# A change to a kernel

A Trainium2 kernel in raw Bass. Each change is traced through the code before it is run; then its result is given, and at the end why.

## The inputs

From the reference program:

~~~python
D_MODEL = 1024
BATCH = 1
SEQ = 256
DEPTH = 2
N_META = 16
GRID_W = 64
GLA_HEADS = 4
GLA_DK = 64
GLA_DV = 128
GLA_KEY = GLA_HEADS * GLA_DK
GLA_VAL = GLA_HEADS * GLA_DV
GLA_RANK = 16
GLA_TAU = 16.0
CHUNK = 64
ATT_HEADS = 8
ATT_KV_HEADS = 2
HEAD_DIM = 64
ATT_Q = ATT_HEADS * HEAD_DIM
ATT_KV = ATT_KV_HEADS * HEAD_DIM
Q_BLOCK = 128
ROPE_THETA = 10000.0
D_FF = 2816
EPS = 1e-6
IN_SIZES = (GLA_KEY, GLA_KEY, GLA_VAL, GLA_VAL, GLA_RANK, GLA_RANK,
            ATT_Q, ATT_KV, ATT_KV, D_MODEL, D_MODEL)
D_IN = sum(IN_SIZES)
SPLIT_POINTS = tuple(int(s) for s in np.cumsum(IN_SIZES)[:-1])
POOL_WINDOWS = (2, 4, 8, 16)
N_POOL_GROUPS = len(POOL_WINDOWS)
POOL_GROUP_DIM = D_MODEL // 8
POOL_DIM = N_POOL_GROUPS * POOL_GROUP_DIM
N_HEADS = D_MODEL // 128
QK_NOPE = 64
QK_ROPE = 32
V_DIM = 64
Q_LORA = 384
KV_LORA = 256
ATTN_DIM = N_HEADS * V_DIM
D_FF_2 = 4 * D_MODEL
N_MOD = 6
IN_SPLITS = (POOL_DIM, Q_LORA, KV_LORA, QK_ROPE, D_MODEL, D_MODEL)
def setup_inputs(seed=0):
    out = dict(first_inputs(seed))
    for name, value in second_inputs(seed + 1).items():
        if name != "x":
            out[name + "_2"] = value
    return out
def setup_inputs(seed=0):
    import zlib
    import numpy as np
    out = dict(_drawn_inputs(seed))
    spreads = {}
    factors = {'gla_b2': 3.128,
     'gla_gn': 6.023,
     'q_norm': 8.0,
     'k_norm': 8.0,
     'b_merge': 8.0,
     'final_norm': 2.754,
     'ln1_g_2': 8.0,
     'ln2_g_2': 4.576,
     'b_ada_2': 2.669,
     'q_norm_g_2': 8.0,
     'kv_norm_g_2': 8.0,
     'pool_scale_2': 8.0,
     'final_g_2': 2.82}
    for name, (base, spread) in spreads.items():
        noise = np.random.default_rng([zlib.crc32(name.encode()), seed]).standard_normal(out[name].shape)
        drawn = base * np.exp(spread * noise) if base else spread * noise
        out[name] = __import__('jax').numpy.asarray(drawn.astype(out[name].dtype))
    for name, factor in factors.items():
        out[name] = (out[name] * factor).astype(out[name].dtype)
    return out
~~~

## The kernel

This version passes the check below. Parts that the changes do not touch are left out, as marked.

~~~python
from collections import namedtuple
from contextlib import ExitStack
import numpy as np
import concourse.bass as bass
from concourse import mybir
F32 = mybir.dt.float32
F32R = mybir.dt.float32r
I32 = mybir.dt.int32
ACT = mybir.ActivationFunctionType
ALU = mybir.AluOpType
AX = mybir.AxisListType.X
P = 128
L = 2
D = 1024
KD = D // P
META = 16
SEQ = 256
T = META + SEQ
N = SEQ
# ... lines 20 to 24 left out
GLA_H, GLA_DK, GLA_DV, CHUNK = 4, 64, 128, 64
TILES = [(0, META), (META, P), (META + P, P)]
CHUNKS = [(0, 0, META)] + [(1 + i // 2, 64 * (i % 2), CHUNK) for i in range(4)]
# ... lines 28 to 56 left out
TA, TB, TN = slice(0, T), slice(META, T), slice(0, N)
# ... lines 58 to 64 left out
def stream(x, kk, cols):
    if isinstance(x, Lying):
        past = x.at + x.turn * (kk % 2)
        return x.tile[:, kk, cols.start + past:cols.stop + past]
    return x[:, kk, cols]
# ... lines 70 to 75 left out
def streams(c, stage):
    hi, lo = {"h": (c.h_hi, c.h_lo), "a": (c.a_hi, c.a_lo), "b": (c.b_hi, c.b_lo), "y": (c.y_hi, c.y_lo)}.get(stage[0], (c.xn_hi, c.xn_lo))
# ... lines 78 to 81 left out
def weight_stream():
    blocks, units, first, at = [], [], {}, 0
    def block(widths):
# ... lines 85 to 91 left out
    def ffn(l, f):
        first["gu", l, f] = len(units)
        for _ in range(2 * FG):
            block([1024, 1024])
        first["dn", l, f] = len(units)
        for _ in range(8):
            block([1408, 1408])
    for l in range(L):
        ffn(l, 0)
        first["mix", l] = len(units)
        for _ in range(MIX1):
            block([1024, 1024])
        ffn(l, 1)
    for l in range(L):
        first["mix2", l] = len(units)
        for widths in M2_UNITS:
            block(widths)
        first["ff1", l] = len(units)
        for _ in range(16):
            block([1024, 1024])
        first["ff2", l] = len(units)
        for _ in range(16):
            block([1024, 1024])
# ... lines 115 to 121 stand in the diff
    "cleared", "pooled", "last_scaled",
]
class Marks:
    def __init__(self, nc, ctx, known):
        self.sem = {n: ctx.enter_context(nc.semaphore(n)) for n in SEMAPHORES}
        self.count = dict.fromkeys(SEMAPHORES, 0)
        self.known, self.value = known, {}
    def up(self, name, key=None, by=1):
        self.count[name] += by
        if key is not None:
            assert (name, key) not in self.value, (name, key)
            self.value[name, key] = self.count[name]
        return self.sem[name], by
    def at(self, name, key):
        return self.sem[name], self.known[name, key] if self.known else 1
    def newest(self, name):
        assert self.count[name] > 0, name
        return self.sem[name], self.count[name]
class Chip:
    def __init__(self, nc, ctx, args):
        self.nc, self.arg = nc, args
        self.bank = [ctx.enter_context(nc.psum_tensor(f"bank{i}", [P, 512], F32)) for i in range(8)]
# ... lines 144 to 157 left out
        self.full, self.gate = sb("full", [P, 2, T]), sb("gate", [P, 2, T])
        self.raw = [sb("raw_a", [P, RAW_W]), sb("raw_b", [P, RAW_W])]
        self.all_hi = sb("w_hi", [P, 4, UNIT_W], F32R, 256, 192)
        self.vb = nc.alloc_sbuf_tensor_at("vb", [P, 3, P], F32, offset=place - 4 * 3 * P)
        self.lt = nc.alloc_sbuf_tensor_at("lt", [P, 3, P], F32, offset=place - 4 * (UNIT_W + 3 * P))
        self.all_lo = sb("w_lo", [P, 4, UNIT_W], F32R, 256, 192)
        self.w_hi, self.w_lo = ([a[:, u, :] for u in range(4)] for a in (self.all_hi, self.all_lo))
# ... lines 165 to 170 left out
        self.v1, self.bada, self.half = sb("v1", [P, V1_ALL]), sb("bada", [P, L, 48]), sb("half", [P, 20])
# ... lines 172 to 176 left out
        self.c_rows, self.ada_raw = sb("c_rows", [P, D]), sb("ada_raw", [P, 2 * D])
# ... lines 178 to 244 left out
    return at if at in (4, 5) else (2, 3, 0, 1)[at - 6] if 5 < at < 10 else at % 4 if at < 22 else (at + 1) % 4
def gate_of(at):
    return at - 10 if at < 12 else at - 14 if at < 22 else at - 15
def f_of(c, n, cols=TN):
    return (c.full, c.gate)[n // 2 % 2][:, n % 2, cols]
def weights_of(c, u):
    w = UNITS[u][2]
    if u in (4, 5):
        return c.early[u - 4]
    return c.w_hi[u % 4][:, 0:w], c.w_lo[u % 4][:, 0:w]
def raw_of(c, u):
# ... lines 256 to 267 stand in the diff
    return (c.full, c.gate, c.sq_pair, c.gate)[i]
def both_ways(c, j):
    return (c.full, c.gate)[j][:, 0, :]
def finish(chains, place):
    for _, end, chain in chains:
        if end == place:
            for _ in chain:
                pass
def step(chains, place):
    for begin, _, chain in chains:
        if place >= begin:
            next(chain, None)
def sync_program(c, k):
    sp, arg = c.nc.sync, c.arg
    ada_after, vectors_after = {}, {}
    for l in range(L):
        for f in range(2):
            b = UNITS[FIRST["gu", l, f]][0]
            ada_after[b + 3 if l or f else b + 4] = (l, f, 0)
            for j in range(1, FG):
                ada_after[b + 2 * j + 5] = (l, f, j)
            ada_after[b + 26] = (l, f, FG)
        if l + 1 < L:
            vectors_after[UNITS[FIRST["dn", l, 1]][0] + 1] = l + 1
    def load(n):
        col, first, count = BLOCKS[n]
        w = sum(UNITS[first + i][2] for i in range(count))
# ... lines 295 to 302 stand in the diff
        elif (l, f) == (0, 0):
            sp.wait_ge(k.sem["w_lo"], BLOCKS[2][1] + BLOCKS[2][2])
        else:
            sp.wait_ge(*k.at("sum_mm", ("ffn", l, f)))
        if j == 0 and (f or l == 0):
            sp.dma_start(c.c_rows[:, :], arg["c_rows"]).then_inc(*k.up("c_in", (l, f), by=16))
        at = (f * 12 + j) * 2 * D
        sp.dma_start(c.ada_raw[:, :], arg["ada_w"][l, :, at:at + 2 * D]).then_inc(*k.up("ada_in", (l, f, j), by=16))
    def load_vectors1(l):
        if l:
            sp.wait_ge(*k.at("x_lo", ("g", "ffn", l - 1, 1, KD - 1)))
            sp.dma_start(c.v1[:, :], arg["vec1"][l]).then_inc(*k.up("vec_in", (1, l), by=16))
# ... lines 315 to 335 stand in the diff
            sp.dma_start(c.cst[:, 0:C_FIRST], arg["const"][:, 0:C_FIRST]).then_inc(*k.up("ones_in", 0, by=16))
        if n == 3:
            load_small()
        if n == 8:
            sp.dma_start(c.cst[:, C_FIRST:], arg["const"][:, C_FIRST:]).then_inc(*k.up("table_in", by=16))
            sp.dma_start(c.msk[:, :, :], arg["masks"].rearrange("p (d t) -> p d t", d=2)).then_inc(*k.up("table_in", by=16))
            sp.dma_start(c.v2[:, :, :], arg["vec2"].rearrange("l p n -> p l n")).then_inc(*k.up("table_in", "all", by=16))
# ... lines 343 to 346 left out
    sp.wait_ge(*k.at("scaled", ("final", 0)))
    sp.dma_start(arg["out"][:, 0:2, :], c.xg[:, 0:2, :]).then_inc(*k.up("out_done", by=16))
    sp.wait_ge(*k.at("last_scaled", "final"))
    sp.dma_start(arg["out"][:, 6:8, :], c.xg[:, 6:8, :]).then_inc(*k.up("out_done", "sp", by=16))
    sp.wait_ge(*k.at("out_done", "sp"))
    sp.wait_ge(*k.at("out_done_act", "act"))
def gpsimd_program(c, k):
# ... lines 354 to 357 left out
    pool.wait_ge(*k.at("fn_v", ("xg", KD - 1)))
# ... lines 359 to 361 left out
def tensor_program(c, k):
    pe, bank, cst = c.nc.tensor, c.bank, c.cst
    free = [[] for _ in range(8)]
    def take(b):
        for name, key in free[b]:
# ... lines 367 to 369 left out
        pe.matmul(o, wh, xh, start=start, stop=False)
        pe.matmul(o, wl, xh, start=False, stop=False)
        return pe.matmul(o, wh, xl, start=False, stop=stop)
    def weights(u):
        pe.wait_ge(k.sem["w_lo"], u + 1)
        return weights_of(c, u)
# ... lines 376 to 378 left out
    def tile(u, b, cols, xh, xl, k_tiles=KD, rows=P):
        take(b)
        wh, wl = weights(u)
        for kk in range(k_tiles):
            s = slice(kk * rows, (kk + 1) * rows)
            m = product(bank[b][0:rows, cols], wh[:, s], wl[:, s], stream(xh, kk, cols), stream(xl, kk, cols), kk == 0, kk == k_tiles - 1)
        end_unit(u, m)
    def first_units(xh, xl, stage):
        for b in range(4):
            take(b)
# ... lines 389 to 405 stand in the diff
        take(b0)
        take(b0 + 1)
        wa, wb = weights(u), weights(u + 1)
        for kk in range(KD):
            pe.wait_ge(*k.at("x_hi", (*stage, kk)))
            s = slice(kk * P, (kk + 1) * P)
            for b, (wh, wl) in enumerate((wa, wb)):
                o = bank[b0 + b][:, cols]
                pe.matmul(o, wh[:, s], stream(xh, kk, cols), start=kk == 0, stop=False)
                pe.matmul(o, wl[:, s], stream(xh, kk, cols), start=False, stop=False)
                if b == 0:
                    pe.wait_ge(*k.at("x_lo", (*stage, kk)))
                m = pe.matmul(o, wh[:, s], stream(xl, kk, cols), start=False, stop=kk == KD - 1)
                if kk == KD - 1:
# ... lines 420 to 440 left out
    def half_tiles(u, bs, cols, xh, xl, ready=()):
# ... lines 442 to 461 left out
    def norm_sum(b, cols, key):
        n = cols.stop - cols.start
        take(b)
        pe.wait_ge(*k.at("sums", (key if key != ("ln1", 0) else "fn", KD - 1)))
        if key == ("ffn", 0, 0):
            pe.wait_ge(*k.at("ones_in", 0))
# ... lines 468 to 471 left out
    def ffn(l, f):
        u, stage, cols = FIRST["gu", l, f], ("ffn", l, f), LIVE[l] if f else TA
        to, (hh, hl) = packed(cols), streams(c, ("h", l, f))
# ... lines 475 to 482 left out
        for g in range(4):
            for half in range(2):
                for j in range(2):
# ... lines 486 to 489 left out
                    if g == 0 and j == 0:
                        pe.wait_ge(*k.at("x_lo", ("h", l, f, FG - 2 + half, 1)))
# ... lines 492 to 498 left out
    def log_gates(l):
        take(4)
        pe.wait_ge(*k.at("x_lo", ("lr", l)))
        xh, xl = streams(c, ("mix", l))
        for kk in range(KD):
# ... lines 504 to 516 left out
    def gla(l):
        pe.wait_ge(*k.at("gla_v", ("la", l, 2)))
        for d in range(2):
            for p in range(2):
# ... lines 521 to 537 left out
                for s, ch in enumerate(ORDER[d][:SUMS[l][d]]):
                    t, po, _ = CHUNKS[ch]
# ... lines 540 to 685 left out
    def mixer(l):
        u0, stage, live = FIRST["mix", l], ("mix", l), LIVE[l]
        leading_units(u0, TA, TA, stage)
        chains = [(3, 6, log_gates(l)), (7, 34, gla(l)), (8, 38, attention(l))]
        for u in range(50):
# ... lines 691 to 709 left out
            elif u < 42:
# ... lines 711 to 714 left out
                xh, xl = streams(c, ("b" if branch_b else "a", l))
# ... lines 716 to 729 left out
    def ff(l):
        u, stage = FIRST["ff1", l], ("ff", l)
# ... lines 732 to 739 left out
        for g in range(4):
            for half in range(2):
                for part in range(2):
                    for j in range(2):
# ... lines 744 to 747 left out
                        if g == 0 and part == 0 and j == 0:
                            pe.wait_ge(*k.at("x_lo", ("f", l, 16 * half + 15)))
# ... lines 750 to 756 left out
    def latent_sum(l, name, squares):
        pe.wait_ge(*k.at("sums", (name, l)))
# ... lines 759 to 847 left out
    def mixer2(l):
        u0, stage = FIRST["mix2", l], ("ln1", l)
# ... lines 850 to 855 left out
        for at in range(47):
# ... lines 857 to 878 left out
            elif at < 39:
# ... lines 880 to 882 left out
                elif at < 35:
# ... lines 884 to 888 left out
            else:
                b = (at - 39) % 4
                if at == 39:
                    tiles_as_ready(u, 0, TN, c.y2_hi, c.y2_lo, ("y2", l))
                elif at > 40:
                    tile(u, b, TN, c.y2_hi, c.y2_lo)
                free[b] = [("tile_v", ("res2", l, at - 39))]
# ... lines 896 to 902 stand in the diff
        if l == 0:
            pe.wait_ge(*k.at("table_in", "all"))
        mixer(l)
        ffn(l, 1)
    for l in range(L):
        mixer2(l)
        ff(l)
    take(7)
    pe.wait_ge(*k.at("sums", ("final", KD - 2)))
    pe.matmul(bank[7][:, TN], c.ones, c.sumsq[:, TB], start=True, stop=False)
    pe.wait_ge(*k.at("square_a", ("final", KD - 1)))
    pe.matmul(bank[7][:, TN], c.ones, c.sq2[:, TN], start=False, stop=True).then_inc(*k.up("sum_mm", "final"))
def scalar_program(c, k):
    nc, bank, cst = c.nc, c.bank, c.cst
    act = nc.scalar
    def load_table(table_set):
        act.add_instruction(mybir.InstLoadActFuncSet(name=nc.get_next_instruction_name(), act_func_set_id=table_set))
    def split_hi(u):
# ... lines 921 to 928 stand in the diff
        assert k.count["w_hi"] == u + 1
    def inverse_root(dst, src, scale, line, key):
        act.activation(dst, src, ACT.Ln, bias=c.eps, scale=scale).then_inc(*k.up(line))
        act.wait_ge(*k.newest(line))
        act.activation(dst, dst, ACT.Exp, scale=-0.5).then_inc(*k.up(line, key))
    def root_of_mean(b, cols, key):
        act.wait_ge(*k.at("sum_mm", key))
        inverse_root(c.rstd[:, cols], bank[b][:, 0:cols.stop - cols.start], 1.0 / D, "rstd", key)
    def square(m, cols, key):
        if m > 2:
            act.wait_ge(*k.at("sums", (key, m - 2)))
        dst = (c.sq, c.sq2)[m % 2][:, 0:cols.stop - cols.start] if m else c.sumsq[:, cols]
        act.activation(dst, c.x[:, m, cols], ACT.Square).then_inc(*k.up("square_a", (key, m)))
    def before_norm(stage, kk, gain, cols, to):
        hi = stream(streams(c, stage)[0], kk, to)
        act.activation(hi, c.x[:, kk, cols], ACT.Copy, scale=gain[:, kk:kk + 1]).then_inc(*k.up("x_hi", ("g", *stage, kk)))
    def normalised(stage, cols, to, held):
# ... lines 946 to 948 left out
        for kk in range(KD):
            f, hi = c.full[:, kk % 2, 0:to.stop - to.start], stream(streams(c, stage)[0], kk, to)
# ... lines 951 to 953 left out
            else:
                act.wait_ge(k.sem["unit_done"], held)
            act.activation(hi, f, ACT.Copy).then_inc(*k.up("x_hi", (*stage, kk)))
            if kk == 4:
                split_hi(held + 2)
    def norm_scale(stage, held):
# ... lines 960 to 963 left out
        else:
            root_of_mean(7, LIVE[stage[1]] if stage[0] == "ffn" and stage[2] else TA if stage[0] == "ffn" else TB, stage)
    def two_norms(stage):
        act.wait_ge(*k.at("sum_mm", stage))
        inverse_root(c.rstd2[:, :], bank[7][:, 0:N], 1.0 / D, "rstd", "fn")
        act.wait_ge(*k.at("fn_v", "sum"))
        inverse_root(c.rstd[:, TB], c.sumsq2[:, :], 1.0 / D, "rstd", stage)
    def shift_column(l, first):
        act.wait_ge(*k.at("mod_v", ("gain", l)))
        hi = streams(c, ("ff" if first else "ln1", l))[0]
        for i, part in enumerate((1.0, 0.5)):
# ... lines 975 to 997 stand in the diff
    def ffn(l, f, after):
        u, stage, cols = FIRST["gu", l, f], ("ffn", l, f), LIVE[l] if f else TA
        to = packed(cols)
        norm_scale(stage, u + 2)
        load_table(SILU_SET)
        for i in range(FG):
            for b in range(4):
# ... lines 1005 to 1010 left out
                else:
                    act.wait_ge(*k.at("gated", (l, f, i, j)))
                    act.activation(stream(streams(c, ("h", l, f))[0], 2 * i + j, to), c.full[:, j, to], ACT.Copy).then_inc(*k.up("x_hi", ("h", l, f, i, j)))
                u += 1
            if i == 0 and (f or l == 0):
                act.wait_ge(*k.at("c_in", (l, f)))
                act.activation(c.c_rows[:, :], c.c_rows[:, :], ACT.Silu).then_inc(*k.up("c_act", (l, f)))
        for g in range(4):
            if g == 3:
                if f == 0:
                    act.wait_ge(*k.at("low_rank_in", l))
                    act.activation(c.lr_hi[:, :], c.lr_raw[:, :], ACT.Copy).then_inc(*k.up("x_hi", ("lr", l)))
                    act.activation(c.w2s[:, :], c.w2c[:, :], ACT.Copy).then_inc(*k.up("x_hi", ("w2", l)))
# ... lines 1024 to 1028 left out
            for s in range(4):
                if not (g == 3 and s == 3):
                    split_hi(u + 4)
                if s >= 2:
# ... lines 1033 to 1037 left out
                    elif l + 1 < L:
                        if m == 0:
                            act.wait_ge(*k.at("vec_in", (1, l + 1)))
                        before_norm(("ffn", l + 1, 0), m, c.v1[:, V_GAIN:V_GAIN + 8], cols, cols)
                    else:
# ... lines 1043 to 1045 left out
                        if m > 2:
                            act.wait_ge(*k.at("sums", ("fn", m - 2)))
                        act.activation(c.gate[:, m % 2, 0:N] if m else c.sumsq2[:, :], c.x[:, m, TB], ACT.Square,
                                       scale=c.vg[:, G_FN + m:G_FN + m + 1]).then_inc(*k.up("square_a", ("fn", m)))
                u += 1
    def log_gates(l):
        act.wait_ge(*k.at("gla_mm", ("lr", l)))
        for s in (0, 64):
            act.activation(c.lrT[s:s + 32, :], bank[4][0:32, 0:T], ACT.Copy).then_inc(*k.up("gla_a", ("lrT", l) if s else ("lr_hi", l)))
# ... lines 1055 to 1067 left out
    def gla(l):
        for i in range(4):
# ... lines 1070 to 1079 left out
            act.activation(c.kend_t[:, i % 2, :, :].rearrange("p t n -> p (t n)"), bank[4][:, 0:3 * P], ACT.Copy).then_inc(
# ... lines 1081 to 1084 left out
        def square(h, to=c.sq):
            act.activation(to[:, live], bank[2 + h % 2][:, live], ACT.Square).then_inc(*k.up("gla_a", ("square", l, h)))
        for p in range(2):
# ... lines 1088 to 1101 left out
            for h in (2 * p, 2 * p + 1):
# ... lines 1103 to 1109 left out
                act.activation(stream(streams(c, ("a", l))[0], h, packed(live)), c.full[:, 0, live], ACT.Copy).then_inc(*k.up("x_hi", ("a", l, h)))
                yield
    def attention(l):
        b_s, b_t, b_o = 5, 6, 7
        live = LIVE[l]
        for j in range(6):
# ... lines 1116 to 1121 left out
            if j < 5:
# ... lines 1123 to 1125 left out
                act.activation(c.sq2[:, live if j < 4 else TA], c.qb[:, j, live] if j < 4 else c.kb[:, :], ACT.Square).then_inc(*k.up("att_a", ("square", l, j)))
# ... lines 1127 to 1137 left out
        def turned(step, j, b, dst):
            act.wait_ge(*k.at("att_mm", ("turned", l, step, j)))
            act.activation(dst, bank[b][:, 0:3 * P].rearrange("p (t n) -> p t n", t=3), ACT.Copy).then_inc(
                *k.up("att_a", ("turned", l, step, j)))
        def output(p):
            act.wait_ge(*k.at("att_mm", ("o", l, p)))
            act.activation(stream(streams(c, ("b", l))[0], p, packed(live)), bank[b_o][:, live], ACT.Copy).then_inc(*k.up("x_hi", ("b", l, p)))
# ... lines 1145 to 1161 left out
    def moved(u, dst, b, key, bias=None, scale=1.0, rows=slice(0, P), cols=TA):
# ... lines 1163 to 1178 left out
        u0, stage, live = FIRST["mix", l], ("mix", l), LIVE[l]
# ... lines 1180 to 1183 left out
        for at in range(50):
# ... lines 1185 to 1256 left out
        for kk in range(n_k):
# ... lines 1258 to 1292 left out
        u0, stage = FIRST["mix2", l], ("ln1", l)
# ... lines 1294 to 1298 left out
        for at in range(47):
# ... lines 1300 to 1370 left out
    def ff(l, after):
        u, stage = FIRST["ff1", l], ("ff", l)
        norm_scale(stage, u + 2)
        def high(n):
            act.wait_ge(*k.at("tile_v", ("f", l, n)))
            act.activation(c.f_hi[:, n, :], f_of(c, n), ACT.Copy).then_inc(*k.up("x_hi", ("f", l, n)))
        for n in range(32):
            split_hi(u + 4)
            act.wait_ge(*k.at("tile_v", ("ff1", l, n)))
            act.activation(f_of(c, n), f_of(c, n), ACT.Relu, bias=f_of(c, n, slice(N, N + 1))).then_inc(*k.up("tile_a", ("relu", l, n)))
# ... lines 1381 to 1408 left out
    for kk in (2, 4):
        act.wait_ge(*k.at("scaled", ("final", kk)))
        act.dma_start(c.arg["out"][:, kk:kk + 2, :], c.xg[:, kk:kk + 2, :]).then_inc(*k.up("out_done_act", "act" if kk == 4 else None, by=16))
def vector_program(c, k):
    dve, bank, cst = c.nc.vector, c.bank, c.cst
    def split_lo(u):
        if u >= len(UNITS) or u < k.count["w_lo"]:
            return
        hi, lo = weights_of(c, u)
        dve.wait_ge(k.sem["w_hi"], u + 1)
        dve.tensor_tensor(lo, raw_of(c, u), hi.bitcast(F32), ALU.subtract).then_inc(*k.up("w_lo"))
        assert k.count["w_lo"] == u + 1
    def low(dst, src, hi, key):
        dve.wait_ge(*k.at("x_hi", key))
        dve.tensor_tensor(dst, src, hi.bitcast(F32), ALU.subtract).then_inc(*k.up("x_lo", key))
    def rope_angles():
# ... lines 1425 to 1435 left out
        dve.tensor_scalar(turns, angle, 1.0 / two_pi, magic, ALU.mult, ALU.add).then_inc(*k.up("rope_v"))
        dve.wait_ge(*k.newest("rope_v"))
        dve.tensor_scalar(turns, turns, -magic, None, ALU.add).then_inc(*k.up("rope_v"))
        for part in (c1, c2, c3):
            dve.wait_ge(*k.newest("rope_v"))
            dve.scalar_tensor_tensor(out=angle, in0=turns, scalar=-part, in1=angle, op0=ALU.mult, op1=ALU.add).then_inc(*k.up("rope_v"))
        dve.wait_ge(*k.newest("rope_v"))
        dve.tensor_scalar(rest, angle, np.pi / 2, None, ALU.add).then_inc(*k.up("rope_v"))
# ... lines 1444 to 1446 left out
        dve.scalar_tensor_tensor(out=rest, in0=turns, scalar=-two_pi, in1=rest, op0=ALU.mult, op1=ALU.add).then_inc(*k.up("rope_v"))
# ... lines 1448 to 1460 left out
        for kk in range(KD):
# ... lines 1462 to 1468 left out
    def before_norm(stage, kk, gain, cols, to):
        hi, lo = (stream(x, kk, to) for x in streams(c, stage))
        dve.wait_ge(*k.at("x_hi", ("g", *stage, kk)))
        dve.scalar_tensor_tensor(out=lo, in0=c.x[:, kk, cols], scalar=gain[:, kk:kk + 1], in1=hi.bitcast(F32),
                                 op0=ALU.mult, op1=ALU.subtract).then_inc(*k.up("x_lo", ("g", *stage, kk)))
# ... lines 1474 to 1481 left out
    def scaled_tile(u, dst, b, key, rows=P):
        dve.wait_ge(k.sem["unit_done"], u + 1)
# ... lines 1484 to 1493 left out
    def shift_column(l, first):
        hi, lo = streams(c, ("ff" if first else "ln1", l))
        for i, part in enumerate((1.0, 0.5)):
            dve.wait_ge(*k.at("x_hi", ("shift", l, first, i)))
            dve.scalar_tensor_tensor(out=lo.tile[:, :, lo.at + N + i], in0=c.mod_all[:, l, first:first + 8], scalar=part, in1=hi.tile[:, :, hi.at + N + i].bitcast(F32),
                                     op0=ALU.mult, op1=ALU.subtract).then_inc(*k.up("x_lo", ("shift", l, first, i)))
    def gains(l):
        dve.wait_ge(*k.at("ada_v", (l, 1, FG)))
        for i, (g, sc) in enumerate(((V_LN1, 8), (V_LN2, 32))):
            o = c.gain[:, l, i, :]
            dve.scalar_tensor_tensor(out=o, in0=c.mod_all[:, l, sc:sc + 8], scalar=1.0, in1=c.v2[:, l, g:g + 8], op0=ALU.add,
# ... lines 1505 to 1509 left out
    def in_place(cols, gain, rstd, key, tiles=range(KD)):
        for kk in tiles:
            dve.scalar_tensor_tensor(out=c.x[:, kk, cols], in0=c.x[:, kk, cols], scalar=gain[:, kk:kk + 1], in1=rstd,
                                     op0=ALU.mult, op1=ALU.mult).then_inc(*k.up("scaled", (key, kk)))
    def add_squares(m, cols, key):
        if m == 0:
            return
        total = c.sumsq[:, cols]
        dve.wait_ge(*k.at("square_a", (key, m)))
# ... lines 1519 to 1531 stand in the diff
        if j == 0:
            dve.wait_ge(*k.at("c_act", (l, f) if f or l == 0 else (l - 1, 1)))
        dve.wait_ge(*k.at("ada_in", (l, f, j)))
        for i in range(2):
            w, n = c.ada_raw[:, i * D:(i + 1) * D], 24 * f + 2 * j + i
            dve.tensor_tensor_reduce(out=w, in0=w, in1=c.c_rows[:, :], scale=1.0, scalar=c.bada[:, l, n:n + 1], op0=ALU.mult, op1=ALU.add,
                                     accum_out=c.mod_all[:, l, n:n + 1]).then_inc(*k.up("ada_v", (l, f, j) if i else None))
    def ffn(l, f, after):
        u, stage, cols = FIRST["gu", l, f], ("ffn", l, f), LIVE[l] if f else TA
        to = packed(cols)
        norm_scale(stage, u + 2)
        for i in range(FG):
            for b in range(4):
                j, key = b - 2, (l, f, i, b - 2)
                if b < 2:
                    dve.wait_ge(k.sem["unit_done"], u + 1)
# ... lines 1548 to 1551 left out
                else:
                    dve.wait_ge(*k.at("gate_a", key))
                    dve.wait_ge(k.sem["unit_done"], u + 1)
                    if i:
                        dve.wait_ge(*k.at("x_lo", ("h", l, f, i - 1, j)))
                    dve.tensor_tensor(c.full[:, j, to], c.gate[:, j, to], bank[b][:, to], ALU.mult).then_inc(*k.up("gated", key))
                split_lo(u + 4)
                if b >= 2:
                    hi, lo = (stream(x, 2 * i + j, to) for x in streams(c, ("h", l, f)))
                    low(lo, c.full[:, j, to], hi, ("h", l, f, i, j))
                u += 1
            if (l, f, i) == (0, 0, 0):
                dve.wait_ge(*k.at("first_in", "all"))
                dve.wait_ge(*k.at("bada_in", 0))
# ... lines 1566 to 1571 left out
        for g in range(4):
# ... lines 1573 to 1576 left out
            for s in range(4):
                if s >= 2:
                    m, b = 2 * g + s - 2, 4 + s - 2
                    dve.wait_ge(k.sem["unit_done"], u + 1)
# ... lines 1581 to 1588 left out
                    dve.tensor_tensor(c.x[:, m, cols], c.x[:, m, cols], part, ALU.add).then_inc(*k.up("tile_v", ("dn", l, f, m)))
# ... lines 1590 to 1593 left out
                if s >= 2:
# ... lines 1595 to 1599 left out
                    else:
                        if m == 0:
                            shift_column(0, 0)
                        if m:
                            dve.wait_ge(*k.at("square_a", ("fn", m)))
                            dve.tensor_tensor(c.sumsq2[:, :], c.sumsq2[:, :], c.gate[:, m % 2, 0:N], ALU.add).then_inc(
# ... lines 1606 to 1608 left out
    def log_gates(l):
        dve.memset(c.la[:, 0, :], 0.0).then_inc(*k.up("gla_v", ("clear", l)))
        dve.wait_ge(*k.at("gla_a", ("lrT", l)))
        dve.tensor_tensor(c.lrT[32:64, :], bank[4][0:32, 0:T], c.lrT[0:32, :].bitcast(F32), ALU.subtract).then_inc(*k.up("gla_v", ("lr_lo", l)))
        yield
        for t, (c0, n) in enumerate(TILES):
            la = c.la[0:n, t, :]
            dve.wait_ge(*k.at("gla_a", ("ln", l, t)))
            dve.scalar_tensor_tensor(out=la, in0=bank[1 + t][0:n, :], scalar=0.0, in1=la, op0=ALU.min, op1=ALU.subtract).then_inc(
# ... lines 1618 to 1620 left out
    def gla(l):
        dve.wait_ge(*k.at("tile_a", ("qk", l, 3)))
        for d in range(2):
            for p in range(2):
# ... lines 1625 to 1627 left out
                last = (META - 1, META + CHUNK - 1) if d == 0 else (0, META)
                dve.tensor_copy(c.decay[:, i, 0:1], c.e_cum[:, 0, last[0]:last[0] + 1]).then_inc(*k.up("gla_v"))
                dve.tensor_copy(c.decay[:, i, 1:5], c.e_cum[:, 0, last[1]:T:CHUNK]).then_inc(*k.up("gla_v"))
# ... lines 1631 to 1641 left out
                for s in range(1, n_sums):
                    dve.wait_ge(*k.newest("gla_v"))
                    dve.scalar_tensor_tensor(out=c.states[:, i, s, :], in0=c.states[:, i, s - 1, :],
                                             scalar=c.decay[:, i, order[s]:order[s] + 1],
                                             in1=bank[3 if CHUNKS[order[s]][1] else 2][:, s * P:(s + 1) * P],
                                             op0=ALU.mult, op1=ALU.add).then_inc(*k.up("gla_v", ("state", l, i) if s == n_sums - 1 else None))
                yield
        live = LIVE[l]
        for p in range(2):
# ... lines 1651 to 1660 left out
            for j in range(2):
                dve.tensor_tensor(both_ways(c, j)[:, live], c.att[2 * j][:, live], c.att[2 * j + 1][:, live], ALU.add).then_inc(
# ... lines 1663 to 1665 left out
            if live == TB:
# ... lines 1667 to 1669 left out
                for h in (2 * p, 2 * p + 1):
                    dve.tensor_tensor(c.full[:, h % 2, live], bank[2 + h % 2][:, live], c.gate[:, h % 2, live], ALU.mult).then_inc(
# ... lines 1672 to 1681 left out
            for h in (2 * p, 2 * p + 1):
# ... lines 1683 to 1692 left out
                hi, lo = (stream(x, h, packed(live)) for x in streams(c, ("a", l)))
                low(lo, f, hi, ("a", l, h))
                yield
    def attention(l):
# ... lines 1697 to 1743 left out
        for step in range(8):
            softmax(step, (0, 1), (b_s, b_t))
            if step and step % 2 == 0:
                p = step // 2 - 1
                hi, lo = (stream(x, p, packed(live)) for x in streams(c, ("b", l)))
# ... lines 1749 to 1751 left out
        hi, lo = (stream(x, 3, packed(live)) for x in streams(c, ("b", l)))
        low(lo, bank[b_o][:, live], hi, ("b", l, 3))
        yield
    def mixer(l):
        u0, stage, live = FIRST["mix", l], ("mix", l), LIVE[l]
# ... lines 1757 to 1764 left out
        for at in range(50):
# ... lines 1766 to 1802 left out
            if l == L - 1 and at in (21, 25):
                for h in ((at - 21) // 2, (at - 21) // 2 + 1):
                    dve.wait_ge(*k.at("gla_v", ("gated", l, h)))
                    hi, lo = (stream(x, h, TN) for x in streams(c, ("a", l)))
# ... lines 1807 to 1810 left out
            if 38 <= at < 42:
                for m in (2 * at - 76, 2 * at - 75):
                    dve.wait_ge(*k.at("x_hi", ("y", l, m)))
                    hi, lo = (stream(x, m, packed(live)) for x in streams(c, ("y", l)))
# ... lines 1815 to 1817 left out
        for kk, part in enumerate(squares, 1):
# ... lines 1819 to 1821 left out
            dve.tensor_tensor(total, total, part, ALU.add).then_inc(*k.up("sums", (name, l) if kk == n_k - 1 else None))
# ... lines 1823 to 1826 left out
        for kk in range(n_k):
# ... lines 1828 to 1830 left out
        for kk in range(n_k):
# ... lines 1832 to 1851 left out
        for _ in range(3):
# ... lines 1853 to 1861 left out
    def pooled(l):
        for b in (c.u_pool, c.s_pool):
            dve.memset(b[:, :, 0:META], 0.0).then_inc(*k.up("pooled"))
        for at in range(7):
# ... lines 1866 to 1868 left out
            if at in (0, 1, 2, 4):
# ... lines 1870 to 1873 left out
                while s < w:
                    dst = c.s_pool[:, i, :]
                    dve.wait_ge(*k.newest("pooled"))
                    dve.tensor_tensor(dst[:, META:T], cur[:, META:T], cur[:, META - s:T - s], ALU.add).then_inc(*k.up("pooled"))
# ... lines 1878 to 1881 left out
                dve.scalar_tensor_tensor(out=c.p_full[:, g, 16:N], in0=cur[:, META + 16:T], scalar=1.0 / w, in1=own[:, 16:N], op0=ALU.mult,
                                         op1=ALU.subtract).then_inc(*k.up("pooled"))
                dve.wait_ge(*k.newest("pooled"))
                dve.tensor_tensor(few, few, own[:, 0:16], ALU.subtract).then_inc(*k.up("pooled", (l, g)))
# ... lines 1886 to 1913 left out
    def mixer2(l):
        u0, stage = FIRST["mix2", l], ("ln1", l)
# ... lines 1916 to 1920 left out
        for at in range(47):
# ... lines 1922 to 1938 left out
            elif 31 <= at < 39:
                dve.wait_ge(*k.at("tile_a", ("gate", l, 15)))
                dve.wait_ge(k.sem["unit_done"], u + 1)
                for j, b in zip((2 * at - 62, 2 * at - 61), bs):
                    g = c.gates2[:, j, :]
                    dve.scalar_tensor_tensor(out=g, in0=g, scalar=1.0, in1=bank[b][:, 0:N], op0=ALU.add, op1=ALU.mult).then_inc(
                        *k.up("tile_v", ("merge2", l, at, b)))
                if at >= 35:
                    dve.wait_ge(*k.newest("tile_v"))
                    for m in (2 * at - 70, 2 * at - 69):
                        g = c.gates2[:, m, :]
                        dve.tensor_tensor(g, g, c.gates2[:, 8 + m, :], ALU.add).then_inc(*k.up("tile_v", ("merged2", l, m)))
            elif at >= 39:
                m = at - 39
                dve.wait_ge(k.sem["unit_done"], u + 1)
                dve.scalar_tensor_tensor(out=c.x[:, m, TB], in0=bank[m % 4][:, 0:N], scalar=c.mod_all[:, l, 16 + m:17 + m], in1=c.x[:, m, TB],
                                         op0=ALU.mult, op1=ALU.add).then_inc(*k.up("tile_v", ("res2", l, m)))
# ... lines 1956 to 1966 left out
            if 35 <= at < 39:
                for m in (2 * at - 70, 2 * at - 69):
                    dve.wait_ge(*k.at("x_hi", ("y2", l, m)))
                    dve.scalar_tensor_tensor(out=c.y2_lo[:, m, :], in0=c.gates2[:, m, :], scalar=0.5, in1=c.y2_hi[:, m, :].bitcast(F32),
                                             op0=ALU.mult, op1=ALU.subtract).then_inc(*k.up("x_lo", ("y2", l, m)))
            u += 1
    def ff(l, after):
        u, stage = FIRST["ff1", l], ("ff", l)
# ... lines 1975 to 1992 left out
        for s in range(32):
            if s % 8 >= 6:
                j = s % 2
                m = 2 * (s // 8) + j
                dve.wait_ge(k.sem["unit_done"], u + 1)
                dve.scalar_tensor_tensor(out=c.x[:, m, TB], in0=bank[4 + j][:, 0:N], scalar=c.mod_all[:, l, 40 + m:41 + m], in1=c.x[:, m, TB],
                                         op0=ALU.mult, op1=ALU.add).then_inc(*k.up("tile_v", ("x2", l, m)))
# ... lines 2000 to 2003 left out
            if s % 8 >= 6:
                if after == "final":
                    if m < KD - 1:
# ... lines 2007 to 2010 left out
                    add_squares(m, TB, after)
                if l + 1 < L:
                    if m == 0:
                        shift_column(l + 1, 0)
                    before_norm(("ln1", l + 1), m, c.gain[:, l + 1, 0, :], TB, TN)
            u += 1
# ... lines 2017 to 2027 stand in the diff
    for l in range(L):
        ffn(l, 0, ("mix", l))
        if l == 0:
            dve.wait_ge(*k.at("cleared", "att"))
            dve.wait_ge(*k.at("table_in", "all"))
        mixer(l)
        ffn(l, 1, ("ffn", l + 1, 0) if l + 1 < L else ("ln1", 0))
# ... lines 2035 to 2039 left out
    for kk in (0, 2, 4):
# ... lines 2041 to 2075 left out
def _constants():
# ... lines 2077 to 2085 left out
    row, col = np.repeat(np.arange(SEQ // 64), 64).astype(f32), np.tile(np.arange(64), SEQ // 64).astype(f32)
# ... lines 2087 to 2090 left out
    which = (d // 32) * 16 + d % 16
# ... lines 2092 to 2110 left out
def _layout(inp):
# ... lines 2112 to 2114 left out
    f["x0"] = h.T.reshape(KD, P, T).transpose(1, 0, 2).reshape(P, KD * T)
# ... lines 2116 to 2119 left out
    w2[:, 96:98, :] = i["gla_b2"].reshape(L, 1, 512)
    f["w2cat"] = w2
    f["lr_w"] = np.stack([_units(i["w_in"][l][:, 1536:1568], 32) for l in range(L)])
    f["vec1"] = np.stack([np.concatenate([
        _columns(i["norm_gains"][l].reshape(-1)), _columns(i["b_merge"][l].reshape(-1)), _columns(i["gla_gn"][l]),
        np.concatenate([i["q_norm"][l]] * 2)[:, None], np.concatenate([i["k_norm"][l]] * 2)[:, None]], axis=1) for l in range(L)])
    f["vecg"] = np.concatenate([_columns(i["final_norm"]), _columns(i["final_g_2"])], axis=1)
    f["ada_w"] = i["w_ada_2"].reshape(L, D, ADA_N // P, P).transpose(0, 3, 2, 1).reshape(L, P, ADA_N // P * D)
    f["c_rows"] = np.broadcast_to(i["c_2"][0], (P, D))
# ... lines 2129 to 2134 stand in the diff
def _layer2(i):
    ws, vs = [], []
    for l in range(L):
        w = i["w_in_2"][l]
        swap = np.roll(np.arange(ROPE), ROPE // 2)
        uq = i["w_uq_2"][l].reshape(QL, MH, QK)
        uq = np.concatenate([uq, uq[:, :, NOPE + swap]], axis=2).reshape(QL, MH * P)
        kr = np.concatenate([w[:, 1152:1184], w[:, 1152 + swap]], axis=1)
        uk = i["w_uk_2"][l].reshape(KVL, 512)
        uv = i["w_uv_2"][l].reshape(KVL, 512)
# ... lines 2145 to 2161 left out
    for _ in range(2):
# ... lines 2163 to 2173 left out
~~~

## The check

Each version is built for the chip and then run in the instruction-level simulator with its race detector on. The run must end, and the outputs must be finite and agree with the reference within bounds. A version can fail by a data race, a semaphore race, a deadlock, NaN or inf, wrong values, a read of memory that it has not written, or a refusal by the build. The simulator fills memory that was never written with NaN and refuses most reads of bytes that still belong to an earlier tile.

## Change 1, to the kernel above

~~~diff
--- before.py
+++ after.py
@@ -115,7 +115,7 @@
     return blocks, units, first
 BLOCKS, UNITS, FIRST = weight_stream()
 SEMAPHORES = [
-    "raw_even", "raw_odd", "piece_in_0", "piece_in_1", "piece_in_2", "piece_in_3", "piece_in_4", "piece_in_5", "piece_in_6", "piece_in_7", "third_in", "x_in_0", "x_in_1", "x_in_2", "x_in_3", "ones_in", "first_in", "table_in", "bada_in", "vec_in", "low_rank_in", "ada_in", "c_in", "out_done", "out_done_act",
+    "raw_even", "raw_odd", "piece_in_0", "piece_in_1", "piece_in_2", "piece_in_3", "piece_in_4", "piece_in_5", "piece_in_6", "piece_in_7", "third_in_0", "third_in_1", "x_in_0", "x_in_1", "x_in_2", "x_in_3", "x_in_4", "ones_in", "first_in", "table_in", "bada_in", "vec_in", "low_rank_in", "ada_in", "c_in", "out_done", "out_done_act",
     "unit_done", "lead_mm", "sum_mm", "gla_mm", "att_mm",
     "w_hi", "piece_hi", "x_hi", "tile_a", "square_a", "rstd", "gla_a", "att_a", "rope_a", "gate_a", "c_act",
     "w_lo", "piece_lo", "x_lo", "scaled", "tile_v", "sums", "gla_v", "att_v", "ada_v", "rope_v", "mod_v", "fn_v", "gated",
@@ -256,12 +256,13 @@
     block, at, w = UNITS[u]
     return (c.ada_raw if block == 2 else c.raw[block % 2])[:, at:at + w]
 PIECES = 8
-def piece_columns(q):
-    return slice(q // 2 * 2 * P, q // 2 * 2 * P + 2 * P)
+X_LOADS = [slice(0, 1), slice(1, 2), slice(2, 4), slice(4, 6), slice(6, 8)]
 def raw_piece(c, q):
-    return c.raw[q % 2][:, 0:2048].rearrange("p (u n) -> p u n", u=2)[:, :, piece_columns(q)]
+    return c.raw[q % 2][:, q // 2 * 4 * P:(q // 2 + 1) * 4 * P]
+def raw_by_unit(c, q):
+    return raw_piece(c, q).rearrange("p (u n) -> p u n", u=4)
 def piece_of(half_units, q):
-    return half_units[:, 2 * (q % 2):2 * (q % 2) + 2, piece_columns(q)]
+    return half_units[:, :, q * P:(q + 1) * P]
 def piece_split(k, name, q):
     return k.at("piece_" + name, q) if q < PIECES - 2 else (k.sem["w_" + name], 2 * (q - PIECES + 2) + 2)
 def square_pair(c, i):
@@ -295,8 +296,12 @@
         if n > 2:
             old = BLOCKS[n - 2 if n != 4 else 0]
             sp.wait_ge(k.sem["w_lo"], old[1] + old[2])
-        sp.dma_start((c.ada_raw if n == 2 else c.raw[n % 2])[:, 0:w], arg["weights"][:, col:col + w]).then_inc(
-            *k.up("third_in" if n == 2 else ("raw_even", "raw_odd")[n % 2], n, by=16))
+        if n == 2:
+            for i in range(2):
+                half = slice(col + i * D, col + i * D + D)
+                sp.dma_start(c.ada_raw[:, i * D:i * D + D], arg["weights"][:, half]).then_inc(*k.up(f"third_in_{i}", 0, by=16))
+            return
+        sp.dma_start(c.raw[n % 2][:, 0:w], arg["weights"][:, col:col + w]).then_inc(*k.up(("raw_even", "raw_odd")[n % 2], n, by=16))
     def load_ada(l, f, j):
         if j:
             sp.wait_ge(*k.at("ada_v", (l, f, j - 1)))
@@ -315,21 +320,23 @@
         sp.dma_start(c.lr_raw[:, :], arg["lr_w"][l]).then_inc(*k.up("low_rank_in", by=16))
         sp.dma_start(c.w2c[:, :], arg["w2cat"][l]).then_inc(*k.up("low_rank_in", l, by=16))
     def load_x(i):
-        sp.dma_start(c.x[:, 2 * i:2 * i + 2, :], x0[:, 2 * i:2 * i + 2, :]).then_inc(*k.up(f"x_in_{i}", 0, by=16))
+        sp.dma_start(c.x[:, X_LOADS[i], :], x0[:, X_LOADS[i], :]).then_inc(*k.up(f"x_in_{i}", 0, by=16))
     def load_piece(q):
-        w = arg["weights"][:, 2048 * (q % 2):2048 * (q % 2) + 2048].rearrange("p (u n) -> p u n", u=2)[:, :, piece_columns(q)]
-        sp.dma_start(raw_piece(c, q), w).then_inc(*k.up(f"piece_in_{q}", 0, by=16))
+        sp.dma_start(raw_piece(c, q), arg["weights"][:, 4 * P * q:4 * P * (q + 1)]).then_inc(*k.up(f"piece_in_{q}", 0, by=16))
     def load_small():
         load_vectors1(0)
         sp.dma_start(c.vg[:, :], arg["vecg"]).then_inc(*k.up("first_in", by=16))
         sp.dma_start(c.posi[RP, :], arg["pos"]).then_inc(*k.up("first_in", "all", by=16))
         sp.dma_start(c.bada[:, :, :], arg["b_ada"].rearrange("l p n -> p l n")).then_inc(*k.up("bada_in", 0, by=16))
     x0 = arg["x0"].rearrange("p (k t) -> p k t", k=KD)
+    load_x(0)
     sp.dma_start(c.v1[:, :], arg["vec1"][0]).then_inc(*k.up("vec_in", (1, 0), by=16))
-    for i in range(4):
+    load_x(1)
+    load_piece(1)
+    for i in range(2, 5):
         load_x(i)
-        load_piece(2 * i)
-        load_piece(2 * i + 1)
+        load_piece(2 * i - 2)
+        load_piece(2 * i - 1)
     for n in range(2, len(BLOCKS)):
         load(n)
         if n == 2:
@@ -389,17 +396,15 @@
         for kk in range(KD):
             s, last = slice(kk * P, (kk + 1) * P), kk == KD - 1
             pe.wait_ge(*k.at("x_hi", (*stage, kk)))
+            pe.wait_ge(*piece_split(k, "hi", kk))
             for u in range(4):
-                if kk % 2 == 0 and u % 2 == 0:
-                    pe.wait_ge(*piece_split(k, "hi", kk + u // 2))
                 pe.matmul(bank[u][:, TA], weights_of(c, u)[0][:, s], stream(xh, kk, TA), start=kk == 0, stop=False)
-            for u in range(4):
-                if kk % 2 == 0 and u % 2 == 0:
-                    pe.wait_ge(*piece_split(k, "lo", kk + u // 2))
-                pe.matmul(bank[u][:, TA], weights_of(c, u)[1][:, s], stream(xh, kk, TA), start=False, stop=False)
             pe.wait_ge(*k.at("x_lo", (*stage, kk)))
             for u in range(4):
-                m = pe.matmul(bank[u][:, TA], weights_of(c, u)[0][:, s], stream(xl, kk, TA), start=False, stop=last)
+                pe.matmul(bank[u][:, TA], weights_of(c, u)[0][:, s], stream(xl, kk, TA), start=False, stop=False)
+            pe.wait_ge(*piece_split(k, "lo", kk))
+            for u in range(4):
+                m = pe.matmul(bank[u][:, TA], weights_of(c, u)[1][:, s], stream(xh, kk, TA), start=False, stop=last)
                 if last:
                     end_unit(u, m)
     def tiles_as_ready(u, b0, cols, xh, xl, stage, lead=None):
@@ -896,7 +901,7 @@
             u += 1
             step(chains, at)
     pe.wait_ge(*k.at("cleared", "first"))
-    for _ in range(5):
+    for _ in range(4):
         pe.matmul(bank[7][:, TA], c.att[0][:, 0:P], c.att[0][:, :], start=True, stop=True)
     for l in range(L):
         ffn(l, 0)
@@ -921,8 +926,10 @@
         if u >= len(UNITS) or u < k.count["w_hi"]:
             return
         block = UNITS[u][0]
-        if UNITS[u][1] == 0:
-            act.wait_ge(*(k.at("third_in", 2) if block == 2 else (k.sem[("raw_even", "raw_odd")[block % 2]], 16 * ((block - 1) // 2))))
+        if block == 2:
+            act.wait_ge(*k.at(f"third_in_{u - 4}", 0))
+        elif UNITS[u][1] == 0:
+            act.wait_ge(k.sem[("raw_even", "raw_odd")[block % 2]], 16 * ((block - 1) // 2))
         if u > 5:
             act.wait_ge(k.sem["unit_done"], u - 3)
         act.activation(weights_of(c, u)[0], raw_of(c, u), ACT.Copy).then_inc(*k.up("w_hi"))
@@ -975,23 +982,25 @@
             act.activation(hi.tile[:, :, hi.at + N + i], c.mod_all[:, l, first:first + 8], ACT.Copy, scale=part).then_inc(*k.up("x_hi", ("shift", l, first, i)))
     def split_piece(q):
         act.wait_ge(*k.at(f"piece_in_{q}", 0))
-        act.activation(piece_of(c.all_hi, q), raw_piece(c, q), ACT.Copy).then_inc(*(k.up("piece_hi", q) if q < PIECES - 2 else k.up("w_hi", by=2)))
+        act.activation(piece_of(c.all_hi, q), raw_by_unit(c, q), ACT.Copy).then_inc(*(k.up("piece_hi", q) if q < PIECES - 2 else k.up("w_hi", by=2)))
     def from_input():
         gain = c.v1[:, V_GAIN:V_GAIN + 8]
         stage = ("ffn", 0, 0)
+        def square_two(i):
+            act.activation(square_pair(c, i)[:, :, :], c.x[:, 2 * i:2 * i + 2, :], ACT.Square).then_inc(*k.up("square_a", (stage, i)))
+        act.dma_start(raw_piece(c, 0), c.arg["weights"][:, 0:4 * P]).then_inc(*k.up("piece_in_0", 0, by=16))
         load_table(LN_EXP_SET)
         act.wait_ge(*k.at("vec_in", (1, 0)))
         for kk in range(KD):
-            if kk % 2 == 0:
-                act.wait_ge(*k.at(f"x_in_{kk // 2}", 0))
+            if kk < 2 or kk % 2 == 0:
+                act.wait_ge(*k.at(f"x_in_{kk if kk < 2 else kk // 2 + 1}", 0))
             before_norm(stage, kk, gain, TA, TA)
-            if kk % 2 == 0:
-                split_piece(kk)
-                split_piece(kk + 1)
-        for i in range(4):
-            if i == 3:
-                act.wait_ge(*k.at("sums", (stage, 0)))
-            act.activation(square_pair(c, i)[:, :, :], c.x[:, 2 * i:2 * i + 2, :], ACT.Square).then_inc(*k.up("square_a", (stage, i)))
+            split_piece(kk)
+            if kk in (3, 5):
+                square_two(kk // 2 - 1)
+        square_two(2)
+        act.wait_ge(*k.at("sums", (stage, 0)))
+        square_two(3)
         split_hi(4)
         split_hi(5)
         act.wait_ge(*k.at("ones_in", 0))
@@ -1519,13 +1528,15 @@
         if m > 1:
             dve.wait_ge(*k.newest("sums"))
         dve.tensor_tensor(total, total, (c.sq, c.sq2)[m % 2][:, 0:cols.stop - cols.start], ALU.add).then_inc(*k.up("sums", (key, m)))
+    def add_two_squares(key, i):
+        total = c.full[:, :, :]
+        dve.wait_ge(*k.at("square_a", (key, i)))
+        if i > 1:
+            dve.wait_ge(*k.at("sums", (key, i - 2)))
+        dve.tensor_tensor(total, total, square_pair(c, i)[:, :, :], ALU.add).then_inc(*k.up("sums", (key, i - 1)))
     def add_input_squares(key):
-        total = c.full[:, :, :]
-        for i in range(1, 4):
-            dve.wait_ge(*k.at("square_a", (key, i)))
-            if i > 1:
-                dve.wait_ge(*k.newest("sums"))
-            dve.tensor_tensor(total, total, square_pair(c, i)[:, :, :], ALU.add).then_inc(*k.up("sums", (key, i - 1)))
+        add_two_squares(key, 2)
+        add_two_squares(key, 3)
         dve.wait_ge(*k.newest("sums"))
         dve.tensor_tensor(c.sumsq[:, :], c.full[:, 0, :], c.full[:, 1, :], ALU.add).then_inc(*k.up("sums", (key, KD - 1)))
     def ada_piece(l, f, j):
@@ -2017,11 +2028,11 @@
     dve.wait_ge(*k.at("vec_in", (1, 0)))
     for kk in range(KD):
         before_norm(("ffn", 0, 0), kk, c.v1[:, V_GAIN:V_GAIN + 8], TA, TA)
-        if kk % 2 == 0:
-            for q in (kk, kk + 1):
-                dve.wait_ge(*piece_split(k, "hi", q))
-                dve.tensor_tensor(piece_of(c.all_lo, q), raw_piece(c, q), piece_of(c.all_hi, q).bitcast(F32), ALU.subtract).then_inc(
-                    *(k.up("piece_lo", q) if q < PIECES - 2 else k.up("w_lo", by=2)))
+        dve.wait_ge(*piece_split(k, "hi", kk))
+        dve.tensor_tensor(piece_of(c.all_lo, kk), raw_by_unit(c, kk), piece_of(c.all_hi, kk).bitcast(F32), ALU.subtract).then_inc(
+            *(k.up("piece_lo", kk) if kk < PIECES - 2 else k.up("w_lo", by=2)))
+        if kk == 6:
+            add_two_squares(("ffn", 0, 0), 1)
     add_input_squares(("ffn", 0, 0))
     split_lo(4)
     split_lo(5)
@@ -2129,6 +2140,7 @@
     f["b_ada"] = np.stack([_columns(i["b_ada_2"][l]) for l in range(L)])
     w2, f["vec2"] = _layer2(i)
     f["weights"] = np.concatenate([_layer1_weights(i, l) for l in range(L)] + w2, axis=1)
+    f["weights"][:, 0:4 * D] = f["weights"][:, 0:4 * D].reshape(P, 4, KD, P).transpose(0, 2, 1, 3).reshape(P, 4 * D)
     f["pos"] = np.broadcast_to(i["positions_2"], (32, SEQ))
     f["const"], f["masks"] = _constants()
     return {k: np.ascontiguousarray(v) for k, v in f.items()}
~~~

### Trace

1. The hunks, in order.
 - SEMAPHORES: "third_in" becomes "third_in_0" and "third_in_1"; "x_in_4" is added.
 - Pieces: `X_LOADS`, a contiguous `raw_piece`, a new `raw_by_unit`, and a `piece_of` covering all four units. These touch raw_a, raw_b, w_hi and w_lo.
 - `load`: block 2 goes into `ada_raw` as two DMAs.
 - SP start: five x loads; pieces 1 to 7 stay on SP.
 - PE `first_units`: new waits and product order on banks 0-3.
 - PE warm-up: 5 matmuls on bank 7 become 4.
 - `split_hi`: waits for block 2.
 - `from_input`: ACT issues piece 0; squares are interleaved with the splits.
 - `add_two_squares`, `add_input_squares`: full, gate, sq_pair, "sums".
 - DVE start loop: one piece per kk, with the first square sum at kk == 6.
 - `_layout`: the first 4096 weight columns are permuted.

2. Semaphore names. `up` and `at` index by name. The new uses are `f"third_in_{i}"` with i = 0, 1, `f"x_in_{i}"` with i = 0..4, and `piece_in_0`, all in the list. The printed code keeps no use of plain "third_in". The count grows by two; 256 exist per core.

3. Does the host layout match the pieces? Originally columns 0:4096 hold units 0-3 of 1024 each (`block([1024, 1024])` twice). `reshape(P, 4, KD, P).transpose(0, 2, 1, 3)` gives [p, kk, u, n], so column 512q + 128u + n holds unit u, k-tile q. `load_piece` reads `4 * P * q:4 * P * (q + 1)`; `raw_by_unit` splits this as u = 4, n = 128; `piece_of` writes `[:, :, q * P:(q + 1) * P]`. For q=0 that is columns 0:128 of every unit, for q=3 384:512, for q=7 896:1024. PE reads `weights_of(c, u)[0][:, s]` with s = kk*128, the same place. Both operands of copy and subtract are [P, 4, 128]. The final reshape needs a copy, so the assignment does not read what it overwrites. Block 2 begins at column 4096, outside the permutation.

4. Raw places. Even q use raw_a at 512*(q//2): 0, 512, 1024, 1536; odd q use raw_b likewise. They are disjoint and end at 2048, the old extent. `vb` and `lt` lie in the last 384 columns of units 3 and 2 of w_hi; the widest unit is 1408, so these are columns from 1024 on, clear of the pieces.

5. Can the raw buffers be refilled too early, since w_lo = 2 no longer means that units 0 and 1 are whole? `load(3)` waits for block 1, `w_lo >= 4`, which piece 7's subtract supplies: 2 from q=6 and 2 from q=7. `load(4)` waits for `BLOCKS[0]`, a value of 2, but SP has already passed 4. Piece 0's DMA, now from ACT, precedes its Copy through `piece_in_0`, and that Copy precedes DVE's read through `piece_hi`. So the refill is ordered after it. Neither buffer is exposed.

6. Other readers of w_hi and w_lo with small values: `piece_split` gives kk=6 the value 2 and kk=7 the value 4. Only ACT raises w_hi and only DVE raises w_lo, in that order. `split_hi(4)` then finds count 4, and its assert needs 5 after one increment. `weights(u)` for later units asks at least 5. The counts agree.

7. x loads against their waits. The slices are 0:1, 1:2, 2:4, 4:6, 6:8. ACT waits at kk=0 for x_in_0, at kk=1 for x_in_1, and at kk = 2, 4, 6 for `kk // 2 + 1` = 2, 3, 4. Every tile has landed before `before_norm`; each semaphore has a single DMA, so 16 means that DMA. DVE reads x after x_hi of that kk, and v1 after vec_in.

8. Is every piece loaded? SP gives 1, then `2 * i - 2` and `2 * i - 1` for i = 2, 3, 4: 2,3; 4,5; 6,7. ACT gives 0. Its DMA is SBUF from DRAM with equal [128, 512] shapes, issued from ACT, which the Trainium skill's DMA page allows for a plain copy. Nothing on ACT before it waits, and `split_piece(0)` waits for its full 16.

9. Block 2. Halves `i * D:i * D + D` go to `ada_raw` from column col + i*1024. `raw_of` for units 4 and 5 reads offsets 0 and 1024, width 1024. `split_hi(4)` waits third_in_0 and `split_hi(5)` waits third_in_1. `return` leaves only `load`; the loop's `if n == 2` still runs. The later overwrite by `load_ada` waits w_lo 6, after both subtracts.

10. Squares. At kk=3 ACT runs `square_two(0)`: x 0:2 into full. At kk=5, `square_two(1)`: x 2:4 into gate. After the loop, 2 goes to sq_pair. Then it waits sums 0 and writes 3 into gate again. DVE at kk=6 waits square_a for key 1, value 2, which also covers square 0 since ACT increments in order. It adds gate into full and raises sums 0. Does square 3 overwrite gate early? Sums 0 is raised by the add that read gate, so no.

11. Sums chain: i=2 waits square_a 2 and sums 0, raises sums 1; i=3 waits square_a 3 and sums 1, raises sums 2. The final add waits `k.newest("sums")`, the third increment, then raises key KD - 1, which `norm_sum` uses. The read-after-write on full within DVE thus has a wait at each link, which the Trainium skill's VectorE page requires.

12. Could ACT and DVE block each other? DVE at kk=6 needs square 1, issued by ACT at kk=5 with no DVE wait before it. ACT's first wait on DVE is sums 0 after kk=7; DVE reaches it at kk=6 needing x_hi 0..6 and piece highs 0..6, all earlier on ACT. DVE's kk=7 needs ACT's kk=7, which also precedes that wait. No cycle.

13. PE `first_units`. Per kk it waits x_hi, piece hi, x_lo, piece lo. DVE raises x_lo before the lo piece of the same kk, matching. The lo waits of every kk are reached on DVE without any PE event, so PE cannot close a cycle. Start is set only on the first hi·hi product at kk = 0, one group per bank 0-3, so no group clears another's written bits. The stop and `end_unit` move to the last lo·hi product at kk=7, the final write of each bank. The three products summed are the same as before.

14. Warm-up with 4 matmuls: no increment hangs on the fifth, and each has start=True. The removed `kk % 2 == 0` waits are replaced by one per kk; coverage was checked in steps 6 and 13.

15. Small operands: `c.x[:, slice(0, 1), :]` and `x0` give [128, 1, T] on both sides. `square_pair` entries full and gate are [P, 2, T], matching x; the allocation of sq_pair is left out, though its use and shape do not change.

16. No fault was found. The riskiest access is the second use of gate by square 3, closed by `act.wait_ge(*k.at("sums", (stage, 0)))`; next is the refill of raw_a, closed by SP's wait for `w_lo >= 4`. The forecast is that the check passes.

Verdict before the run: it passes the check (chance of passing: 92 in 100).

### Result

The version passed the check. It also gave the right result on a Trainium2 chip.

## Why change 1 passed

A near version failed with a semaphore race:

~~~text
SemaphoreRace: Activation (I-17397) waits for semaphore $110 third_in >= 16, which can be met by SP (I-161) (incremented it to 16) and also by SP (I-162) (incremented it to 32): on hardware the wait may pass after either.
~~~

From that version to this one:

~~~diff
--- before.py
+++ after.py
@@ -116,5 +116,5 @@
 BLOCKS, UNITS, FIRST = weight_stream()
 SEMAPHORES = [
-    "raw_even", "raw_odd", "piece_in_0", "piece_in_1", "piece_in_2", "piece_in_3", "piece_in_4", "piece_in_5", "piece_in_6", "piece_in_7", "third_in", "x_in_0", "x_in_1", "x_in_2", "x_in_3", "x_in_4", "ones_in", "first_in", "table_in", "bada_in", "vec_in", "low_rank_in", "ada_in", "c_in", "out_done", "out_done_act",
+    "raw_even", "raw_odd", "piece_in_0", "piece_in_1", "piece_in_2", "piece_in_3", "piece_in_4", "piece_in_5", "piece_in_6", "piece_in_7", "third_in_0", "third_in_1", "x_in_0", "x_in_1", "x_in_2", "x_in_3", "x_in_4", "ones_in", "first_in", "table_in", "bada_in", "vec_in", "low_rank_in", "ada_in", "c_in", "out_done", "out_done_act",
     "unit_done", "lead_mm", "sum_mm", "gla_mm", "att_mm",
     "w_hi", "piece_hi", "x_hi", "tile_a", "square_a", "rstd", "gla_a", "att_a", "rope_a", "gate_a", "c_act",
@@ -300,5 +300,5 @@
             for i in range(2):
                 half = slice(col + i * D, col + i * D + D)
-                sp.dma_start(c.ada_raw[:, i * D:i * D + D], arg["weights"][:, half]).then_inc(*k.up("third_in", i, by=16))
+                sp.dma_start(c.ada_raw[:, i * D:i * D + D], arg["weights"][:, half]).then_inc(*k.up(f"third_in_{i}", 0, by=16))
             return
         sp.dma_start(c.raw[n % 2][:, 0:w], arg["weights"][:, col:col + w]).then_inc(*k.up(("raw_even", "raw_odd")[n % 2], n, by=16))
@@ -928,5 +928,5 @@
         block = UNITS[u][0]
         if block == 2:
-            act.wait_ge(*k.at("third_in", u - 4))
+            act.wait_ge(*k.at(f"third_in_{u - 4}", 0))
         elif UNITS[u][1] == 0:
             act.wait_ge(k.sem[("raw_even", "raw_odd")[block % 2]], 16 * ((block - 1) // 2))
~~~

Change 1 splits block 2 into two DMAs that nothing orders: SP issues them back to back from `for i in range(2)`. The easiest break is the wait of `split_hi(4)`, which needs only the first half. It holds because each half has its own name: `k.up(f"third_in_{i}", 0, by=16)` is matched by `act.wait_ge(*k.at(f"third_in_{u - 4}", 0))`. A value of 16 can then only mean that that half has landed.

The near version put both halves on `third_in` under keys 0 and 1, so the waits were for 16 and 32. Its message says the wait `third_in >= 16` can be met by I-161 (to 16) and by I-162 (to 32). These are likely the two half loads, and I-17397 likely the Copy of unit 4.

The rule comes from the message. The Trainium skill's DMA page gives the chip's ground for it: engines finish independently, so increments of a later DMA can fill an earlier one's count while its bytes are still stale. No chip run of the near version is shown.

Waiting for a total is different: the three `table_in` DMAs share a name, but the printed waits use key "all", set by the last, a count of 48. `x_in_0` to `x_in_4` keep one DMA per name, like `third_in_0` and `third_in_1`.

The trace in hindsight. Step 9 looked at the deciding place and paired `third_in_0` and `third_in_1` with units 4 and 5, but never said why two names are needed. Step 7 stated that reason only for the x loads: "each semaphore has a single DMA". Step 16 ranked gate and raw_a above it, so the risk shown by the near run was not weighed.

Step 4 rested on unprinted values: `UNIT_W` and the widths in `M2_UNITS` are left out. Step 8's "Nothing on ACT before it waits" rested on the unprinted start of the ACT program. The pass shows that the check found no fault at either place.

To carry over. When one load is split into several DMAs that may be in flight together and a consumer waits for part of them, check that each part has its own semaphore; a shared one is safe for a wait on the full total, and for a wait on less only if each increment that the wait does not count is ordered after the wait or after the increments that it counts.
